# A change to a kernel

A Trainium2 kernel in raw Bass. Each change is traced through the code before it is run; then its result is given, and at the end why.

## The inputs

From the reference program:

~~~python
D_MODEL = 2048
BATCH = 1
SEQ = 512
DEPTH = 1
GRID_W = 64
CTX_LEN = 256
EPS = 1e-6
A_HEADS = 8
A_DK = 128
A_DV = 128
A_W = A_HEADS * A_DV
A_CONV = 5
A_CHUNK = 64
B_HEADS = 8
B_KV = 2
B_HD = 128
B_W = B_HEADS * B_HD
Q_BLOCK = 128
ROPE_THETA = 10000.0
CONV_CH = 2 * A_HEADS * A_DK + A_W
IN_COLS = 2 * A_HEADS * A_DK + 2 * A_W + 4 * A_HEADS + 2 * B_W + 2 * B_KV * B_HD + 2 * D_MODEL
kernel_name = 'hybrid_gdn_gqa_dit_block'
_drawn_inputs = setup_inputs
def setup_inputs(seed: int = 0) -> dict:
    key = jax.random.key(seed)
    ks = jax.random.split(key, 18)
    f32 = jnp.float32
    nrm = lambda k, shape, s: jax.random.normal(k, shape, f32) * s
    dt = jnp.exp(jax.random.uniform(ks[9], (DEPTH, 2, A_HEADS), f32,
                                    minval=float(np.log(1e-3)), maxval=float(np.log(1e-1))))
    return {
        'x': nrm(ks[0], (BATCH, SEQ, D_MODEL), 1.0),
        'c': nrm(ks[1], (BATCH, D_MODEL), 1.0),
        'ctx': nrm(ks[2], (BATCH, CTX_LEN, D_MODEL), 1.0),
        'c_ctx': nrm(ks[3], (D_MODEL,), 1.0),
        'w_mod': nrm(ks[4], (DEPTH, D_MODEL, 3 * D_MODEL), 0.5 * D_MODEL ** -0.5),
        'b_mod': nrm(ks[5], (DEPTH, 3 * D_MODEL), 0.01),
        'norm_w': 1.0 + nrm(ks[6], (DEPTH, D_MODEL), 0.02),
        'w_in': nrm(ks[7], (DEPTH, D_MODEL, IN_COLS), D_MODEL ** -0.5),
        'conv_w': nrm(ks[8], (DEPTH, A_CONV, CONV_CH), A_CONV ** -0.5),
        'a_log': jnp.log(jax.random.uniform(ks[10], (DEPTH, 2, A_HEADS), f32, minval=1.0, maxval=16.0)),
        'dt_bias': dt + jnp.log(-jnp.expm1(-dt)),
        'a_norm_w': 1.0 + nrm(ks[11], (DEPTH, A_DV), 0.02),
        'q_norm_w': 1.0 + nrm(ks[12], (DEPTH, B_HD), 0.02),
        'k_norm_w': 1.0 + nrm(ks[13], (DEPTH, B_HD), 0.02),
        'w_proj_a': nrm(ks[14], (DEPTH, A_W, D_MODEL), A_W ** -0.5),
        'w_proj_b': nrm(ks[15], (DEPTH, B_W, D_MODEL), B_W ** -0.5),
        'w_out': nrm(ks[16], (DEPTH, D_MODEL, D_MODEL), D_MODEL ** -0.5),
    }
def setup_inputs(seed=0):
    import zlib
    import numpy as np
    out = dict(_drawn_inputs(seed))
    spreads = {}
    factors = {'ctx': 5.595,
     'c_ctx': 4.62,
     'b_mod': 8.0,
     'norm_w': 8.0,
     'a_log': 2.847,
     'a_norm_w': 8.0,
     'q_norm_w': 8.0,
     'k_norm_w': 8.0}
    for name, (base, spread) in spreads.items():
        noise = np.random.default_rng([zlib.crc32(name.encode()), seed]).standard_normal(out[name].shape)
        drawn = base * np.exp(spread * noise) if base else spread * noise
        out[name] = __import__('jax').numpy.asarray(drawn.astype(out[name].dtype))
    for name, factor in factors.items():
        out[name] = (out[name] * factor).astype(out[name].dtype)
    return out
~~~

## The kernel

This version passes the check below. Parts that the changes do not touch are left out, as marked.

~~~python
from contextlib import ExitStack
import numpy as np
import concourse.bass as bass
from concourse import mybir
P = 128
DM = 2048
SEQ = 512
CTX = 256
TOK = SEQ + CTX
HEADS = 8
CONV = 5
KV = 2
HD = 128
KT = DM // P
LT = SEQ // P
CT = CTX // P
NT = LT + CT
# ... lines 18 to 23 left out
IDENT, LE, GE, GT, LT_, ONES, STAGE = 0, 128, 256, 384, 512, 640, 768
# ... lines 25 to 27 left out
def shape_constants():
# ... lines 29 to 38 left out
    assert consts.shape == (P, NCONST)
# ... lines 40 to 44 left out
def projection_plan():
    groups, pieces = [], []
    def group(kind, col, width, per_piece, **more):
        g = dict(kind=kind, col=col, width=width, first=len(pieces), **more)
# ... lines 49 to 60 left out
    for first, col, n in ((0, COL_AZ, 4), (8, COL_BZ, 4), (16, COL_BR, 16)):
        for j in range(n):
            group("gate", col + 256 * j, 256, 4, row=first + 2 * j)
    for j in (0, 1):
        group("bq", COL_BQ + 512 * j, 512, 2, half=j)
    for j in range(4):
        group("modg", 2 * DM + 512 * j, 512, 2, j=j)
    for j in range(8):
        for branch in (0, 1):
            g = dict(kind="merge", first=len(pieces), j=j, branch=branch)
# ... lines 71 to 77 left out
def scan_plan():
# ... lines 79 to 81 left out
    for step in range(NT):
        for half in range(2):
            lat, last = step >= CT, step == NT - 1
            pairs.append(dict(tiles=(fwd[step], bwd[step]), half=half, lat=lat, last=last, first=len(slots)))
# ... lines 86 to 95 left out
def build(nc, x, c, ctx, c_ctx, w_mod, b_mod, norm_w, w_in, conv_w, a_log, dt_bias, a_norm_w, q_norm_w,
# ... lines 97 to 99 left out
    GROUPS, PIECES = projection_plan()
    PAIRS, SLOTS = scan_plan()
    NP = len(PIECES)
    CONVS = [g for g in GROUPS if g["kind"] == "conv"]
    ITEMS = [dict(what=g["what"], head=2 * g["pair"] + j, g=gi, j=j) for gi, g in enumerate(CONVS) for j in (0, 1)]
    G_CONV0 = [g["kind"] for g in GROUPS].index("conv")
    G_AB = G_CONV0 + len(CONVS)
    MODS = [g for g in GROUPS if g["kind"] == "mod"]
    NM = MODS[-1]["last"] + 1
    MODGS = [gi for gi, g in enumerate(GROUPS) if g["kind"] == "modg"]
    G_BKV = G_AB + 1
    GATES = [gi for gi, g in enumerate(GROUPS) if g["kind"] == "gate"]
    BQS = [gi for gi, g in enumerate(GROUPS) if g["kind"] == "bq"]
    OUTS = [gi for gi, g in enumerate(GROUPS) if g["kind"] == "out"]
    N_GATE0 = GROUPS[GATES[0]]["first"]
    N_BQ0 = GROUPS[BQS[0]]["first"]
    N_MODG0 = GROUPS[MODGS[0]]["first"]
# ... lines 117 to 128 stand in the diff
        return range(n, n + MODG_STEPS[i % 8])
    X_AT = [1 + 4 * t for t in range(NT)]
    H_AT = [max(g["last"] + 2, X_AT[-1] + 5) for g in MODS if g["scale"]]
    def slot_at(n, q):
        i = 4 * (n - N_GATE0 - 1) + q
        return SLOTS[i] if N_GATE0 < n < N_BQ0 and i < len(SLOTS) else None
    base = 16512
    A_CONST, A_SMALL, A_RING = 0, 6688, 11104
    A_MASKS = 4 * NCONST
    assert A_MASKS + 1024 <= A_SMALL
    A_H = A_RING + 24576
    A_C = A_H + 65536
    A_G = A_C + 32768
    A_T = A_G + 65536
# ... lines 143 to 147 left out
    def small(name, shape):
# ... lines 149 to 152 left out
        assert small_top[0] <= A_RING, small_top[0] - A_RING
# ... lines 154 to 192 left out
    qT = at("qT", [P, HEADS, SEQ], G_Q)
    kTl = at("kT_latent", [P, HEADS, SEQ], G_K)
    vl = at("v_latent", [P, LT, 1024], G_V)
    kTc = at("kT_context", [P, HEADS, CTX], G_O)
    vc = at("v_context", [P, CT, 1024], G_O + 8192)
# ... lines 198 to 210 left out
    SS = at("states", [P, 2, HEADS, P], A_T)
    gst = [at(f"gate_stage{i}", [P, 512], A_T + 8192 + 2048 * i) for i in range(2)]
    o_acc = at("o_acc", [P, LT, 1024], G_O)
    bqr = at("bq_rows", [P, LT, 1024], A_C)
    kvr = at("kv_rows", [P, NT, 512], A_C + 16384)
    mrow_g = at("mod_gate_rows", [2, 512], A_T + 8192)
    sqj = at("square_out", [P, P], A_T + 12288)
    qhT = at("att_qT", [P, HEADS, SEQ], A_H)
    khT = at("att_kT", [P, KV, TOK], A_H + 16384)
    PTt = at("probsT", [P, NT, SEQ], A_H + 34816)
    atmp = [at(f"a_tmp{i}", [P, 512], A_C + 2048 * i) for i in range(2)]
# ... lines 222 to 229 left out
    a_lo = at("a_lo", [P, 8, SEQ], A_G + 16384, f32r)
# ... lines 231 to 242 left out
    with ExitStack() as stack:
        PS = stack.enter_context(nc.psum_tensor("psum", [P, 8 * 512], f32))
        sems = {}
        def S(name):
            if name not in sems:
                sems[name] = stack.enter_context(nc.semaphore(name))
            return sems[name]
        def bank(b, n=512, off=0):
            return PS[:, b * 512 + off:b * 512 + off + n]
        def bank4(b, w=128):
            return PS[:, b * 512:b * 512 + 4 * w].rearrange("p (u n) -> p u n", u=4)
        ident = consts[:, IDENT:IDENT + P]
# ... lines 255 to 271 left out
        def src_of(p):
            w = {"merge": (w_proj_a, w_proj_b)[p.get("branch", 0)], "out": w_out, "mod": w_mod, "modg": w_mod}.get(p["kind"], w_in)
# ... lines 274 to 283 left out
        def accs_free_needed(eng, gi):
            g = GROUPS[gi]
            if g["kind"] == "mod" and gi >= 2:
                eng.wait_ge(S("mod_rows"), gi - 1)
            if g["kind"] == "modg" and gi > MODGS[0]:
                eng.wait_ge(S("modg_cols"), MODGS.index(gi))
            if g["kind"] == "conv" and gi - G_CONV0 >= 2:
                eng.wait_ge(S("conv_raw"), 2 * (gi - G_CONV0 - 1))
            if g["kind"] == "ab":
                eng.wait_ge(S("v_evac"), 8)
            if g["kind"] == "bkv":
                eng.wait_ge(S("conv_raw"), 24)
            if g["kind"] == "gate":
                k = GATES.index(gi)
                if k < 2:
                    eng.wait_ge(S("kv_evac"), 2 * k + 2)
                else:
                    eng.wait_ge(S("gate_evac"), 2 * (k - 1))
            if g["kind"] == "bq":
# ... lines 303 to 308 stand in the diff
                if g["j"] >= 2:
                    eng.wait_ge(S("m_psum"), 2 * (g["j"] - 1))
            if g["kind"] == "out":
                k = g["j"]
                if k < 2:
                    eng.wait_ge(S("m_psum"), 14 + 2 * k)
                else:
                    eng.wait_ge(S("out_psum"), 4 * (k - 1))
        block = stack.enter_context(nc.Block())
        @block.sync
        def _(sp):
# ... lines 320 to 335 left out
                sp.wait_ge(S(f"out_dma{i}"), 16 * 4)
        @block.gpsimd
        def _(pool):
            for t in range(NT):
                if t >= 2:
                    pool.wait_ge(S("xt_ready"), 4 * (t - 1))
                src = x[0, t * P:(t + 1) * P, :] if t < LT else ctx[0, (t - LT) * P:(t - LT + 1) * P, :]
                pool.dma_start(xt[t % 2][:], src).then_inc(S(f"x_in{t % 2}"), 16)
            pool.dma_start(alog[:], a_log[0].rearrange("d h -> (d h)").partition_broadcast(P)).then_inc(S("alog_in"), 16)
            pool.dma_start(dtb[:], dt_bias[0].rearrange("d h -> (d h)").partition_broadcast(P)).then_inc(S("alog_in"), 16)
            pool.wait_ge(S("h_lo"), 2 * KT)
# ... lines 347 to 355 stand in the diff
                    m = (GT, LT_)[d]
                    mask = consts[:, m:m + P].unsqueeze(1).to_broadcast([P, 4, P])
                    if pi:
                        last_read = ("at", "gram")[not PAIRS[pi - 1]["lat"]]
                        pool.wait_ge(S(f"gd{d}"), [s["i"] for s in SLOTS if s["pair"] == pi - 1 and s["kind"] == last_read][0] + 1)
                    for part_t, g_t in ((GMH, g_hi), (GML, g_lo)):
# ... lines 362 to 367 stand in the diff
                    pool.memset(o_acc[:], 0.0).then_inc(S("oacc0"), 1)
                for d in (0, 1):
                    pool.wait_ge(S(f"gd{d}"), pr["first"] + 1)
                    m = (GE, LE)[d]
                    pool.tensor_tensor(DD[d][:], DD[d][:], consts[:, m:m + P].unsqueeze(1).to_broadcast([P, 4, P]),
                                       ALU.mult).then_inc(S(f"dmask{d}"), 1)
            for d in (0, 1):
                pool.wait_ge(S(f"gd{d}"), len(SLOTS))
            pool.dma_start(wrow[:, 0:P], q_norm_w[0].partition_broadcast(P)).then_inc(S("tab_in"), 16)
            pool.dma_start(wrow[:, P:2 * P], k_norm_w[0].partition_broadcast(P)).then_inc(S("tab_in"), 16)
            pool.dma_start(cs[:], rope_in.rearrange("(t p) n -> p t n", p=P)).then_inc(S("tab_in"), 16)
            for t in range(NT):
                pool.dma_start(kvr[:, t, :], kv_scr[t]).then_inc(S("kv_in"), 16)
            for i in range(2):
                pool.wait_ge(S(f"gate_spill{i}"), 16 * HEADS)
            def z_load(k):
                if k >= 2:
                    if k - 2 < HEADS:
                        pool.wait_ge(S("a_tmp"), k - 1)
                    else:
                        pool.wait_ge(S("b_tmp"), k - 1 - HEADS)
# ... lines 389 to 394 left out
            for k in range(HEADS + 2):
                z_load(k)
            for k in range(HEADS + 2, 2 * HEADS):
                z_load(k)
            pool.wait_ge(S("qt_ready"), HEADS)
# ... lines 400 to 419 left out
        def _(act):
# ... lines 421 to 425 left out
            def hi_part(n):
# ... lines 427 to 433 left out
                act.activation(part(whi[i % 2], p), part(place, p), ACT.Copy).then_inc(S("w_hi"), 1)
# ... lines 435 to 442 left out
            def x_columns(t):
                for q4 in range(4):
                    n = 4 * t + q4
                    act.wait_ge(S("xt_ready"), n + 1)
                    act.activation(xnT[:, 4 * q4:4 * q4 + 4, t * P:(t + 1) * P], bank4(n % 4), ACT.Copy).then_inc(
                        S("xt_evac"), 1)
            def h_hi_parts(j):
                for k in range(4 * j, 4 * j + 4):
                    act.wait_ge(S("h_ready"), k + 1)
                    act.activation(h_hi[:, k, :], xnT[:, k, 0:SEQ], ACT.Copy)
                    act.activation(hc_hi[:, k, :], xnT[:, k, SEQ:TOK], ACT.Copy).then_inc(S("h_hi"), 1)
            def conv_raw(ci):
# ... lines 455 to 461 left out
                b0 = 3 * (it["g"] % 2)
                lat = act.activation(rawc[ci % 2][:, 2:2 + SEQ], bank(b0 + it["j"]), ACT.Copy)
                if it["what"] == "q":
                    lat.then_inc(S("conv_raw"), 1)
                else:
                    act.activation(rawc[ci % 2][:, 518:774], bank(b0 + 2, 256, 256 * it["j"]), ACT.Copy).then_inc(
# ... lines 468 to 482 left out
            def gdn(slot):
                k, n, pr = slot["kind"], slot["n"], PAIRS[slot["pair"]]
                for d in (0, 1):
                    ps = bank4(4 + 2 * d + slot["i"] % 2)
                    done = S(f"gd{d}")
                    if k == "correct" and n == len(BLOCKS) - 1:
                        act.wait_ge(S(f"gy{d}"), slot["pair"] + 1)
                        for u in range(4):
                            col = unit_col(d, pr["tiles"][d], 4 * pr["half"] + u)
                            ins = act.activation(XX[d][:, u, :], YY[d][:, u, :], ACT.Copy, scale=betar[:, col:col + 1])
# ... lines 493 to 497 left out
                    elif k == "flip":
                        c0 = 64 * d
                        act.activation(XX[d][c0:c0 + 64, :, c0:c0 + 64], ps[c0:c0 + 64, :, c0:c0 + 64],
                                       ACT.Copy).then_inc(done, 1)
                    elif k == "at":
                        act.activation(YY[d][:], ps, ACT.Copy).then_inc(done, 1)
                    elif k == "z":
                        act.activation(ZZ[d][:], ps, ACT.Copy).then_inc(done, 1)
                    elif k == "kt":
                        for u in range(4):
                            h, tile = 4 * pr["half"] + u, pr["tiles"][d]
                            ins = act.activation(LL[d][:, u, :], ps[:, u, :], ACT.Copy,
                                                 scale=DEC[:, tile * 2 + d, 1, h:h + 1])
                        ins.then_inc(done, 1)
            def bq_rows(j):
# ... lines 513 to 519 stand in the diff
                squares[0] += 1
                act.wait_ge(S("qk_ssq"), squares[0])
            squares = [0]
            def modg_rows(k):
                act.wait_ge(S("w_used"), GROUPS[MODGS[k]]["last"] + 1)
                if k == 0:
                    for i in range(2):
                        act.wait_ge(S(f"gate_spill{i}"), 16 * len(GATES))
                else:
                    act.wait_ge(S("modg_cols_mm"), k)
                act.activation(mrow_g[:], bank(7)[0:2], ACT.Copy).then_inc(S("modg_rows"), 1)
            def q_squares(j):
                for t in range(LT):
                    for h in range(4):
                        square(16 * j + 4 * t + h, bqr[:, t, (4 * j + h) * P:(4 * j + h + 1) * P])
            def qk_std(step, a0, a1):
                act.wait_ge(S("qk_var"), step)
                act.activation(ssq_a[:, a0:a1], ssq_a[:, a0:a1], ACT.Sqrt).then_inc(S("qk_std"), 1)
            act.wait_ge(S("cols"), 2)
            act.activation(sc2[:].rearrange("p k v -> p v k"), cols[:, 0:32].rearrange("p (v k) -> p v k", v=2),
                           ACT.Silu).then_inc(S("silu_c"), 1)
            for n in range(N_MODG0):
                hi_part(n + 1)
                for t in range(NT):
                    if n == X_AT[t]:
                        x_square(t)
# ... lines 546 to 549 left out
                for gi, g in enumerate(MODS):
                    if n == g["last"] + 1:
# ... lines 552 to 554 left out
                        act.activation(mrow[:], bank(4 + gi % 2)[0:2], ACT.Copy).then_inc(S("mod_rows"), 1)
# ... lines 556 to 558 left out
                r = n - N_FIN
                if r == 0:
                    for d in (0, 1):
                        act.wait_ge(S(f"gd{d}"), len(SLOTS))
                if 0 <= r < LT:
                    for h in range(HEADS):
                        k = 8 * r + h
                        if k:
                            act.wait_ge(S("o_ssq"), k)
                        act.activation(sqj[:], o_acc[:, r, h * P:(h + 1) * P], ACT.Square,
                                       accum_out=ssq_o[:, k:k + 1]).then_inc(S("o_ssq"), 1)
# ... lines 570 to 575 stand in the diff
                            square(32 + 2 * t + kv, kvr[:, t, kv * P:(kv + 1) * P])
                    qk_std(1, 32, 44)
                if 7 <= r < 11:
                    for h in (2 * (r - 7), 2 * (r - 7) + 1):
                        act.wait_ge(S("a_tmp"), h + 1)
                        act.activation(a_hi[:, h, :], atmp[h % 2][:], ACT.Copy).then_inc(S("a_hi"), 1)
                if n == GROUPS[BQS[0]]["last"] + 1:
                    bq_rows(0)
                if n == GROUPS[BQS[0]]["last"] + 2:
                    q_squares(0)
                    qk_std(2, 0, 16)
# ... lines 587 to 593 left out
                if n == GROUPS[G_BKV]["first"] + 4:
                    act.wait_ge(S("w_used"), GROUPS[G_AB]["last"] + 1)
                    act.wait_ge(S("conv_done"), 24)
                    act.activation(ab_c[:, 0:SEQ], bank(6)[0:32], ACT.Copy)
                    act.activation(ab_c[:, SEQ:TOK], bank(7, 256, 256)[0:32], ACT.Copy).then_inc(S("ab_cols"), 1)
                if n == GROUPS[G_BKV]["first"] + 5:
                    act.wait_ge(S("ab_rows"), 1)
                    ab = bank(6, NT * 32).rearrange("p (t c) -> p t c", t=NT)
                    act.activation(beta[:].rearrange("p (t c) -> p t c", t=NT), ab[:, :, 0:16], ACT.Sigmoid).then_inc(
                        S("beta"), 1)
                    act.wait_ge(S("negabs"), 1)
                    ln(act.activation(ab_t[1][:], ab_t[1][:], ACT.Exp))
                    ln(act.activation(ab_t[2][:], ab_t[1][:], ACT.Ln, bias=1.0))
                    act.wait_ge(S("alog_in"), 32)
                    act.activation(alog[:], alog[:], ACT.Exp).then_inc(S("ab_exp"), 1)
# ... lines 609 to 614 stand in the diff
                if n == N_GATE0:
                    g = GROUPS[G_BKV]
                    for t in range(NT):
                        if t == 0:
                            act.wait_ge(S("w_used"), g["last"] + 1)
                            act.wait_ge(S("conv_done"), 24)
                            act.wait_ge(S("prep"), 1)
                        act.activation(kvst[t][:], bank(t), ACT.Copy).then_inc(S("kv_evac"), 1)
                    for t in range(NT):
                        act.wait_ge(S("kv_evac"), t + 1)
                        act.dma_start(kv_scr[t], kvst[t][:]).then_inc(S("kv_spill"), 16)
                for q in range(4):
# ... lines 627 to 630 left out
                    if q in (0, 2) and n and GROUPS[pg]["kind"] == "gate" and n - 1 == GROUPS[pg]["last"]:
# ... lines 632 to 634 left out
                        row = GROUPS[pg]["row"] + j
                        if j == 0:
                            act.wait_ge(S("w_used"), n)
                        if k == 0:
                            act.wait_ge(S("kv_spill"), 16 * NT)
                        if k >= 2:
                            act.wait_ge(S(f"gate_spill{k % 2}"), 16 * (k // 2))
                        act.activation(gst[k % 2][:], bank(2 * (GATES.index(pg) % 2) + j),
                                       ACT.Silu if row < 16 else ACT.Sigmoid).then_inc(S("gate_evac"), 1)
                        act.wait_ge(S("gate_evac"), k + 1)
                        act.dma_start(gate_scr[row], gst[k % 2][:]).then_inc(S(f"gate_spill{k % 2}"), 16)
            bq_rows(1)
# ... lines 647 to 655 stand in the diff
            def att_exp(i):
                act.wait_ge(S("negmax"), i + 1)
                if i >= 2:
                    act.wait_ge(S("pt_ready"), i - 1)
                act.activation(probs[i % 2][:], PS[:, (i % 2) * 1024:(i % 2) * 1024 + TOK], ACT.Exp,
                               bias=nmax[:, i:i + 1], scale=HD ** -0.5, accum_out=rsum[:, i:i + 1]).then_inc(
                    S("exp_done"), 1)
            att_exp(0)
            for i in range(32):
                if i % 8 == MODG_END:
# ... lines 666 to 672 left out
                act.activation(PTt[:, :, qt * P:(qt + 1) * P],
                               PS[:, 2048:2048 + TOK].rearrange("p (t n) -> p t n", t=NT), ACT.Copy).then_inc(
# ... lines 675 to 679 left out
                if qt == 2 and 3 <= h < 7:
                    q_columns(h + 1, 6)
                if qt == 1 and h >= 1:
                    act.wait_ge(S("b_tmp"), h)
                    act.activation(b_hi[:, h - 1, :], btmp[:], ACT.Copy).then_inc(S("b_hi"), 1)
            hi_part(N_MERGE0)
            hi_part(N_MERGE0 + 1)
            act.wait_ge(S("b_tmp"), HEADS)
            act.activation(b_hi[:, HEADS - 1, :], btmp[:], ACT.Copy).then_inc(S("b_hi"), 1)
            for n in range(N_MERGE0, NP):
                if n > N_MERGE0:
                    hi_part(n + 1)
                for j in (n - N_MERGE0 - 4,):
                    if j >= 0 and j % 4 == 0 and j // 4 < 8:
                        for jj in (0, 1):
                            m = 2 * (j // 4) + jj
                            act.wait_ge(S("m_tmp"), m + 1)
                            act.activation(m_hi[:, m, :], mtmp[2 * (m % 2)][:], ACT.Copy).then_inc(S("m_hi"), 1)
        @block.vector
        def _(dve):
# ... lines 700 to 774 left out
            def v_rows(ci):
# ... lines 776 to 779 left out
                dve.tensor_copy(vc[:, :, h * P:(h + 1) * P], bank(7, 256, 128).rearrange("p (t n) -> p t n", t=CT)).then_inc(
# ... lines 781 to 783 left out
            def gdn(slot):
                k, n, pr = slot["kind"], slot["n"], PAIRS[slot["pair"]]
                half = pr["half"]
                for d in (0, 1):
# ... lines 788 to 792 left out
                    if k == "gram":
                        dve.wait_ge(S(f"dmask{d}"), slot["pair"] + 1)
                        for u in range(4):
                            col = unit_col(d, tile, 4 * half + u)
# ... lines 797 to 801 left out
                    elif k == "couple":
# ... lines 803 to 822 left out
                        for e in (0, 1):
                            iv = odd1(ident, 1, d, e).unsqueeze(1).to_broadcast([P, 4, 64, 1])
                            yv = YY[d][:].rearrange("p u (b e s) -> p u b e s", e=2, s=1)[:, :, :, e, :]
                            if e == (0 if d else 1):
                                last = dve.tensor_tensor(yv, iv, PM[d][:].unsqueeze(3), ALU.subtract)
# ... lines 828 to 847 left out
                    elif k == "ks":
                        for u in range(4):
                            h = 4 * half + u
# ... lines 851 to 854 left out
                    elif k == "qs":
                        if slot["pair"] == 2 * CT:
                            dve.wait_ge(S("oacc0"), 1)
                        for u in range(4):
                            h = 4 * half + u
# ... lines 860 to 863 left out
                    elif k == "az":
                        o = o_acc[:, tile, 4 * half * P:(4 * half + 4) * P].rearrange("p (u n) -> p u n", u=4)
                        dve.tensor_tensor(o, ps, o, ALU.add).then_inc(done, 1)
                    elif k == "kz":
                        for u in range(4):
                            h = 4 * half + u
                            s = SS[:, d, h, :]
# ... lines 871 to 873 left out
            def out_rows(j):
                dve.wait_ge(S("w_used"), GROUPS[OUTS[j]]["last"] + 1)
# ... lines 876 to 892 left out
            def a_columns(h):
# ... lines 894 to 897 left out
                dve.scalar_tensor_tensor(out=atmp[h % 2][:], in0=bank(4 + h % 4), scalar=cols[:, 96:97], in1=zst[h % 2][:],
                                         op0=ALU.mult, op1=ALU.mult).then_inc(S("a_tmp"), 1)
# ... lines 900 to 903 left out
            def rope_tables():
                dve.wait_ge(S("tab_in"), 48)
                for w0, tab in ((0, qtab), (128, ktab)):
                    for hf in (0, 1):
                        wv = wrow[:, w0 + 64 * hf:w0 + 64 * hf + 64].unsqueeze(1).to_broadcast([P, LT, 64])
                        for sn in (0, 1):
                            ln(dve.tensor_tensor(tab[:, :, 128 * hf + 64 * sn:128 * hf + 64 * sn + 64],
                                                 cs[:, :, 64 * sn:64 * sn + 64], wv, ALU.mult))
# ... lines 912 to 920 left out
            def qk_var(count, a0, a1):
                dve.wait_ge(S("qk_ssq"), count)
                dve.tensor_scalar(ssq_a[:, a0:a1], ssq_a[:, a0:a1], 1.0 / P, EPS, ALU.mult, ALU.add).then_inc(
                    S("qk_var"), 1)
# ... lines 925 to 927 left out
            def q_tile(j, t):
                rv = bqr[:, t, 512 * j:512 * j + 512].rearrange("p (h n) -> p h n", h=4)
# ... lines 930 to 933 left out
            def k_tile(t):
                rv = kvr[:, t, 0:256].rearrange("p (h n) -> p h n", h=2)
# ... lines 936 to 939 left out
                else:
                    ins = dve.tensor_tensor(rv, rv, wrow[:, 128:256].unsqueeze(1).to_broadcast([P, 2, P]), ALU.mult)
                    ins.then_inc(S("k_ctx_rows"), 1)
# ... lines 943 to 947 left out
            for n in range(N_MODG0):
# ... lines 949 to 955 left out
                    if n == g["last"] + 2:
                        mod_columns(gi)
                for j in range(4):
                    if n == H_AT[j]:
                        h_columns(j)
                    if n == H_AT[j] + 1:
                        h_lo_parts(j)
                r = n - N_FIN
                if r == 4:
                    dve.wait_ge(S("o_ssq"), 32)
# ... lines 966 to 984 stand in the diff
                if n == GROUPS[BQS[0]]["last"] + 3:
                    qk_rstd(2, 0, 16)
                for t in range(LT):
                    if n == GROUPS[BQS[0]]["last"] + 4 + t:
                        q_tile(0, t)
                for gi, g in enumerate(CONVS):
                    e = n - g["last"]
                    if e in (1, 2):
                        conv(2 * gi + e - 1)
                    if e in (3, 4) and g["what"] == "v":
                        v_rows(2 * gi + e - 3)
                if n == GROUPS[G_BKV]["first"] + 5:
# ... lines 997 to 1016 left out
                    dve.scalar_tensor_tensor(out=v3(gdec), in0=v3(ab_t[0]), scalar=-1.0,
                                             in1=alog[:].unsqueeze(1).to_broadcast([P, NT, 16]),
                                             op0=ALU.mult, op1=ALU.mult).then_inc(S("g_ready"), 1)
                    dve.wait_ge(S("item_pe"), 24)
                    ln(dve.tensor_scalar(rk[:], bank(7, 48), EPS, None, ALU.add))
                    dve.tensor_scalar(rq[:], bank(7, 32, 48), EPS, None, ALU.add).then_inc(S("ssq_eps"), 1)
                    dve.wait_ge(S("ssq_std"), 1)
                    ln(dve.reciprocal(rk[:], rk[:]))
                    ln(dve.reciprocal(rq[:], rq[:]))
                    ln(dve.tensor_scalar(rq[:], rq[:], float(HD ** -0.5), None, ALU.mult))
                    v4 = lambda t: t[:].rearrange("p (t d h) -> p t d h", t=NT, d=2)
# ... lines 1028 to 1033 stand in the diff
                    ln(dve.tensor_copy(g_hi[:], gdec[:]))
                    dve.tensor_tensor(g_lo[:], gdec[:], g_hi[:].bitcast(f32), ALU.subtract).then_inc(S("prep"), 1)
                for q in range(4):
                    s = slot_at(n, q)
                    if s and s["kind"] not in ON_SCALAR:
                        gdn(s)
            def att_max(i):
                dve.wait_ge(S("sc_ready"), i + 1)
                ln(dve.reduce_max(nmax[:, i:i + 1], PS[:, (i % 2) * 1024:(i % 2) * 1024 + TOK], axis=AX.X))
                dve.tensor_scalar(nmax[:, i:i + 1], nmax[:, i:i + 1], -float(HD ** -0.5), None, ALU.mult).then_inc(
                    S("negmax"), 1)
            def b_parts(h):
                dve.wait_ge(S("pv_done"), h + 1)
                k = HEADS + h
# ... lines 1048 to 1052 left out
            for i in range(32):
# ... lines 1054 to 1059 left out
                if i % 8 == MODG_END:
                    modg_columns(i // 8)
                if i == 2:
                    qk_var(44, 16, 32)
                if i == 3:
                    qk_rstd(3, 16, 32)
                if i in (4, 6, 7, 8):
                    q_tile(1, (4, 6, 7, 8).index(i))
# ... lines 1068 to 1071 left out
            b_parts(HEADS - 1)
            for n in range(N_MERGE0, NP):
# ... lines 1074 to 1076 left out
                if e >= 4 and e % 4 == 0 and e // 4 <= 8:
                    j = e // 4 - 1
                    for jj in (0, 1):
                        m = 2 * j + jj
                        b0 = 4 * (j % 2)
# ... lines 1082 to 1086 left out
                        ln(dve.tensor_tensor(t0[:], bank(b0 + jj), gsig[m % 4][:, 0, :], ALU.mult))
                        dve.tensor_tensor(t1[:], bank(b0 + 2 + jj), gsig[m % 4][:, 1, :], ALU.mult).then_inc(
# ... lines 1089 to 1104 left out
        def _(pe):
            pe.wait_ge(S("const_in"), 16)
            pe.wait_ge(S("rows_in"), 96)
            pe.transpose(bank(7, 97), rows[:], ident[0:97, 0:97]).then_inc(S("rowsT"), 1)
            pe.transpose(bank(6, 120), crows[:], ident[0:120, 0:120]).then_inc(S("rowsT"), 1)
            def x_transposes(t):
                pe.wait_ge(S("xn"), t + 1)
                for q4 in range(4):
# ... lines 1113 to 1115 left out
                    for u in range(4):
                        k = 4 * q4 + u
                        ins = pe.transpose(bank4(n % 4)[:, u, :], xt[t % 2][:, k * P:(k + 1) * P], ident)
                    ins.then_inc(S("xt_ready"), 1)
            def mod_cols(rows_t, b, name, count):
                pe.wait_ge(S(f"{name}_rows"), count)
                for q in range(4):
                    ins = pe.transpose(bank(b, 2, 2 * q), rows_t[:, q * P:(q + 1) * P], ident[0:2, 0:2])
                ins.then_inc(S(f"{name}_cols_mm"), 1)
            def item_work(ci):
# ... lines 1126 to 1128 left out
                if it["what"] == "v":
                    if ci > 8:
                        pe.wait_ge(S("v_evac"), ci - 8)
                    for t in range(LT):
                        pe.transpose(bank4(6)[:, t, :], a[:, t * P:(t + 1) * P], ident)
                    for t in range(CT):
                        ins = pe.transpose(bank(7, P, 128 + t * P), a[:, 516 + t * P:516 + (t + 1) * P], ident)
# ... lines 1136 to 1144 left out
            def three(out_ap, lhs, rhs, first, last, shared=False):
                (lh, ll), (rh, rl) = lhs, rhs
                pe.matmul(out_ap, lh, rh, start=first, stop=False, skip_group_check=shared)
# ... lines 1148 to 1150 left out
            def gdn(slot):
                k, n, pr, i = slot["kind"], slot["n"], PAIRS[slot["pair"]], slot["i"]
                half = pr["half"]
                for d in (0, 1):
# ... lines 1155 to 1161 left out
                    if slot["pair"] == 0 and k == "ks":
                        pe.wait_ge(S("states0"), 1)
# ... lines 1164 to 1167 left out
                    for u in range(4):
                        h = 4 * half + u
# ... lines 1170 to 1188 left out
                        elif k == "couple" and n == 0:
                            ins = pe.transpose(ps[:, u, :], LL[d][:, u, :], ident)
# ... lines 1191 to 1196 left out
                        elif k == "flip":
                            ins = pe.transpose(ps[:, u, :], YY[d][:, u, :], ident)
                        elif k == "at":
                            ins = pe.transpose(ps[:, u, :], DD[d][:, u, :], ident)
                        elif k == "kt":
                            ins = pe.transpose(ps[:, u, :], kt, ident)
                        elif k == "ks":
                            ins = pe.matmul(ps[:, u, :], kt, SS[:, d, h, :], start=True, stop=True)
                        elif k == "z":
                            ins = pe.matmul(ps[:, u, :], XX[d][:, u, :], RR[d][:, u, :], start=True, stop=True)
                        elif k == "qs":
                            ins = pe.matmul(ps[:, u, :], qt, SS[:, d, h, :], start=True, stop=True)
# ... lines 1209 to 1213 left out
            def piece(n):
                p = PIECES[n]
                gi = p["g"]
                g = GROUPS[gi]
                first, last = n == g["first"], n == g["last"]
                ins = None
                if first:
                    accs_free_needed(pe, gi)
                kind = p["kind"]
                if whole[n]:
                    place, loaded, count = raw_of(n)
                    pe.wait_ge(loaded, count)
                    b0 = 4 + gi % 2 if kind == "mod" else 7
                    for kk in range(p["nk"]):
                        ins = pe.matmul(bank(b0)[0:2], sc2[:, p["k0"] + kk, :], part3(place, p)[:, kk, :],
                                        start=first and kk == 0, stop=last and kk == p["nk"] - 1)
# ... lines 1230 to 1234 left out
                for kk in range(p["nk"]):
                    k = p["k0"] + kk
                    st, sp_ = first and kk == 0, last and kk == p["nk"] - 1
# ... lines 1238 to 1241 left out
                    if kind in ("conv", "gate", "merge"):
                        src = (h_hi, h_lo)
                        b0 = 3 * ((gi - G_CONV0) % 2)
                        if kind == "gate":
                            b0 = 2 * (GATES.index(gi) % 2)
                        if kind == "merge":
                            src = ((a_hi, a_lo), (b_hi, b_lo))[p["branch"]]
                            b0 = 4 * (p["j"] % 2) + 2 * p["branch"]
                        for j in (0, 1):
                            w = (wh[:, kk, j * P:(j + 1) * P], wl[:, kk, j * P:(j + 1) * P])
                            ins = three(bank(b0 + j), w, (src[0][:, k, :], src[1][:, k, :]), st, sp_)
                        if kind == "conv" and g["what"] != "q":
                            for j in (0, 1):
                                w = (wh[:, kk, j * P:(j + 1) * P], wl[:, kk, j * P:(j + 1) * P])
                                ins = three(bank(b0 + 2, 256, 256 * j), w, (hc_hi[:, k, :], hc_lo[:, k, :]),
                                            st and j == 0, sp_, shared=True)
                        if kind == "gate":
                            if kk == p["nk"] - 1:
                                ins.then_inc(S("w_used"), 1)
                            s = slot_at(n, kk)
                            if s:
                                if s["i"] == 0:
                                    pe.wait_ge(S("prep"), 1)
                                    pe.wait_ge(S("triangles"), 2)
# ... lines 1266 to 1278 stand in the diff
                                l = (h_hi[:, k, t * P:(t + 1) * P], h_lo[:, k, t * P:(t + 1) * P])
                            else:
                                l = (hc_hi[:, k, (t - LT) * P:(t - LT + 1) * P], hc_lo[:, k, (t - LT) * P:(t - LT + 1) * P])
                            ins = three(bank(b0 + t), l, (wh[:, kk, :], wl[:, kk, :]), st, sp_)
                if kind == "ab":
                    for dst, (src_h, src_l) in ((bank(6), (h_hi, h_lo)), (bank(7, 256, 256), (hc_hi, hc_lo))):
                        for k in range(KT):
                            ins = three(dst[0:32], (wh[:, k, :], wl[:, k, :]), (src_h[:, k, :], src_l[:, k, :]),
                                        k == 0, k == KT - 1)
                if kind != "gate":
                    ins.then_inc(S("w_used"), 1)
            pe.wait_ge(S("silu_c"), 1)
            for n in range(N_MODG0):
                piece(n)
                for t in range(NT):
                    if n == X_AT[t] + 3:
                        x_transposes(t)
                for gi, g in enumerate(MODS):
                    if n == g["last"] + 1:
# ... lines 1298 to 1311 stand in the diff
                        pe.wait_ge(S("y_ready"), LT)
                    for h in (2 * (r - 6), 2 * (r - 6) + 1):
                        if h >= 4:
                            pe.wait_ge(S("a_tmp"), h - 3)
                        for t in range(LT):
                            ins = pe.transpose(bank4(4 + h % 4)[:, t, :], o_acc[:, t, h * P:(h + 1) * P], ident)
                        ins.then_inc(S("yt_ready"), 1)
                for gi, g in enumerate(CONVS):
                    e = n - g["last"]
                    if e in (3, 4):
                        item_work(2 * gi + e - 3)
                if n == GROUPS[G_BKV]["first"] + 4:
                    pe.wait_ge(S("ab_cols"), 1)
                    for t in range(NT):
                        ins = pe.transpose(bank(6, 32, 32 * t), ab_c[:, t * P:(t + 1) * P], ident[0:32, 0:32])
                    ins.then_inc(S("ab_rows"), 1)
                if n == GROUPS[G_BKV]["first"] + 6:
                    pe.wait_ge(S("g_ready"), 1)
                    sums = bank(6, NT * 2 * 24).rearrange("p (t d w h) -> p t d w h", d=2, w=3, h=8)
                    logs = gdec[:].rearrange("p (t d h) -> p t d h", d=2, h=8)
                    for d in (0, 1):
                        for w, m in enumerate(((LE, GT, ONES), (GE, LT_, ONES))[d]):
                            ins = pe.matmul(sums[:, :, d, w, :], consts[:, m:m + P], logs[:, :, d, :], start=True, stop=True)
                    ins.then_inc(S("cum"), 1)
            def q_transposes(h, b):
                pe.wait_ge(S("q_rot"), LT if h < 4 else 2 * LT)
# ... lines 1338 to 1351 stand in the diff
                b = 2 * (i % 2)
                q = qhT[:, h, qt * P:(qt + 1) * P]
                kv = h // (HEADS // KV)
                pe.matmul(bank(b), q, khT[:, kv, 0:512], start=True, stop=True)
                pe.matmul(bank(b + 1, 256), q, khT[:, kv, 512:TOK], start=True, stop=True).then_inc(S("sc_ready"), 1)
            scores(0)
            for i in range(32):
                if i < 31:
                    scores(i + 1)
                h, qt = divmod(i, 4)
                for n in modg_pieces(i):
                    piece(n)
                if i % 8 == MODG_END:
# ... lines 1365 to 1371 left out
                for t in range(NT):
                    ins = pe.transpose(PS[:, 2048 + t * P:2048 + (t + 1) * P], probs[i % 2][:, t * P:(t + 1) * P], ident)
                ins.then_inc(S("pt_ready"), 1)
                if qt == 3:
# ... lines 1376 to 1378 left out
                    if 3 <= h < 7:
                        pe.wait_ge(S("qt_evac"), h + 2)
                    kv = h // (HEADS // KV)
                    for t in range(NT):
                        ins = pe.matmul(bank(6), kvr[:, t, 256 + kv * P:256 + (kv + 1) * P], PTt[:, t, :],
                                        start=(t == 0), stop=(t == NT - 1))
                    ins.then_inc(S("pv_done"), 1)
            for n in range(N_MERGE0, NP):
                if n in (N_MERGE0, N_MERGE0 + 2):
                    pe.wait_ge(S("a_lo" if n == N_MERGE0 else "b_lo"), HEADS)
                piece(n)
                if n == N_MERGE0 + 1:
                    pe.wait_ge(S("pt_evac"), 32)
                    pe.wait_ge(S("b_tmp"), HEADS)
                    pe.wait_ge(S("modg_cols"), 4)
                    for k in range(KT):
                        pe.wait_ge(S("gcb"), k + 1)
                        pe.matmul(bank(4 + k // 4, P, (k % 4) * P), gcb[k % 4][:], ident, start=True, stop=True).then_inc(
# ... lines 1397 to 1409 left out
~~~

## The check

Each version is built for the chip and then run in the instruction-level simulator with its race detector on. The run must end, and the outputs must be finite and agree with the reference within bounds. A version can fail by a data race, a semaphore race, a deadlock, NaN or inf, wrong values, a read of memory that it has not written, or a refusal by the build. The simulator fills memory that was never written with NaN and refuses most reads of bytes that still belong to an earlier tile.

## Change 1, to the kernel above

~~~diff
--- before.py
+++ after.py
@@ -117,12 +117,12 @@
     N_MERGE0 = GROUPS[MODGS[-1]]["last"] + 1
     N_OUT0 = GROUPS[OUTS[0]]["first"]
     N_FIN = N_GATE0 + 1 + -(-len(SLOTS) // 4)
-    assert N_FIN + 13 <= N_BQ0, N_FIN - N_BQ0
+    assert N_FIN + 15 <= N_BQ0, N_FIN - N_BQ0
     whole = [p["kind"] in ("mod", "modg") for p in PIECES]
     parts_made = np.cumsum([not w for w in whole]).tolist()
     SPLIT = [n for n in range(NP) if not whole[n]]
-    MODG_STEPS = (1, 1, 2, 1, 2, 1, 0, 0)
-    MODG_END = MODG_STEPS.index(0)
+    MODG_STEPS = (2, 1, 1, 0, 2, 1, 1, 0)
+    MODG_END = len(MODG_STEPS) - 1
     assert sum(MODG_STEPS) == 8
     def modg_pieces(i):
         n = N_MODG0 + 8 * (i // 8) + sum(MODG_STEPS[:i % 8])
@@ -303,6 +303,8 @@
                 k = BQS.index(gi)
                 if k == 0:
                     eng.wait_ge(S("gate_evac"), 2 * len(GATES) - 2)
+                else:
+                    eng.wait_ge(S("a_tmp"), HEADS)
             if g["kind"] == "merge" and g["branch"] == 0:
                 if g["j"] == 1:
                     eng.wait_ge(S("grow_evac"), 4)
@@ -347,9 +349,7 @@
             for i in range(2):
                 pool.memset(rawc[i][:], 0.0).then_inc(S("pads"), 1)
             pool.wait_ge(S("prep"), 1)
-            pool.wait_ge(S("kv_spill"), 16 * NT)
             pool.wait_ge(S("w_used"), N_GATE0)
-            pool.memset(SS[:], 0.0).then_inc(S("states0"), 1)
             for pi, pr in enumerate(PAIRS):
                 for d in (0, 1):
                     col = unit_col(d, pr["tiles"][d], 4 * pr["half"])
@@ -362,6 +362,9 @@
                         ins = pool.tensor_tensor(part_t[d][:], mask,
                                                  g_t[:, col:col + 4].bitcast(f32).unsqueeze(2).to_broadcast([P, 4, P]), ALU.mult)
                     ins.then_inc(S(f"gm{d}"), 1)
+                if pi == 0:
+                    pool.wait_ge(S("kv_spill"), 16 * NT)
+                    pool.memset(SS[:], 0.0).then_inc(S("states0"), 1)
                 if pr["lat"] and not PAIRS[pi - 1]["lat"]:
                     for d in (0, 1):
                         pool.wait_ge(S(f"gd{d}"), pr["first"])
@@ -513,7 +516,7 @@
                 act.wait_ge(S("w_used"), GROUPS[BQS[j]]["last"] + 1)
                 act.wait_ge(S("a_lo"), HEADS)
                 for t in range(LT):
-                    act.activation(bqr[:, t, 512 * j:512 * j + 512], bank(t), ACT.Copy).then_inc(S("bq_evac"), 1)
+                    act.activation(bqr[:, t, 512 * j:512 * j + 512], bank(4 * j + t), ACT.Copy).then_inc(S("bq_evac"), 1)
             spills = [0]
             def square(i, src):
                 act.activation(sqj[:], src, ACT.Square, accum_out=ssq_a[:, i:i + 1]).then_inc(S("qk_ssq"), 1)
@@ -570,6 +573,7 @@
                 if r == 4:
                     act.wait_ge(S("o_var"), 1)
                     act.activation(ssq_o[:], ssq_o[:], ACT.Sqrt).then_inc(S("o_std"), 1)
+                if r == 11:
                     act.wait_ge(S("kv_in"), 16 * NT)
                     for t in range(NT):
                         for kv in range(KV):
@@ -609,6 +613,7 @@
                     act.wait_ge(S("ssq_eps"), 1)
                     ln(act.activation(rk[:], rk[:], ACT.Sqrt))
                     act.activation(rq[:], rq[:], ACT.Sqrt).then_inc(S("ssq_std"), 1)
+                if n == GROUPS[G_BKV]["first"] + 6:
                     act.wait_ge(S("cum"), 1)
                     act.activation(DEC[:].rearrange("p a b c -> p (a b c)"), bank(6, NT * 2 * 24), ACT.Exp).then_inc(
                         S("decays"), 1)
@@ -647,9 +652,9 @@
             def q_columns(h, b):
                 act.wait_ge(S("qt_ready"), h + 1)
                 act.activation(qhT[:, h, :], bank(b), ACT.Copy).then_inc(S("qt_evac"), 1)
-            for h in range(4):
-                q_columns(h, h)
             for kv in range(KV):
+                q_columns(2 * kv, 2 * kv)
+                q_columns(2 * kv + 1, 2 * kv + 1)
                 act.wait_ge(S("kt_ready"), kv + 1)
                 act.activation(khT[:, kv, :], PS[:, (4 + 2 * kv) * 512:(4 + 2 * kv) * 512 + TOK], ACT.Copy).then_inc(
                     S("kt_evac"), 1)
@@ -966,19 +971,21 @@
                     ln(dve.tensor_tensor(ssq_o[:], ssq_o[:], rq[:], ALU.mult))
                     ln(dve.tensor_tensor(ssq_o[:], ssq_o[:], rq[:], ALU.mult))
                     dve.tensor_scalar(ssq_o[:], ssq_o[:], 1.0 / P, EPS, ALU.mult, ALU.add).then_inc(S("o_var"), 1)
-                    qk_var(12, 32, 44)
                 if r == 5:
                     y_rows()
                 if r == 6:
+                    rope_tables()
+                if r == 11:
+                    qk_var(12, 32, 44)
+                if r == 12:
                     qk_rstd(1, 32, 44)
-                    rope_tables()
                 if 7 <= r < 11:
                     for h in (2 * (r - 7), 2 * (r - 7) + 1):
                         a_columns(h)
                     for h in (2 * (r - 7), 2 * (r - 7) + 1):
                         a_lo_part(h)
-                if 11 <= r < 13:
-                    for t in range(3 * (r - 11), 3 * (r - 11) + 3):
+                if 13 <= r < 15:
+                    for t in range(3 * (r - 13), 3 * (r - 13) + 3):
                         k_tile(t)
                 if n == GROUPS[BQS[0]]["last"] + 2:
                     qk_var(28, 0, 16)
@@ -1028,6 +1035,7 @@
                     rkb = rk[:].rearrange("p (t h) -> p t h", t=NT).unsqueeze(2).to_broadcast([P, NT, 2, 8])
                     ln(dve.tensor_tensor(v4(betar), v4(beta), rkb, ALU.mult))
                     ln(dve.tensor_tensor(v4(crow), v4(betar), rkb, ALU.mult))
+                if n == GROUPS[G_BKV]["first"] + 7:
                     dve.wait_ge(S("decays"), 1)
                     ln(dve.tensor_scalar(ngr[:].rearrange("p (a h) -> p a h", h=8), DEC[:, :, 0, :], -1.0, None, ALU.mult))
                     ln(dve.tensor_tensor(v4(ngr), v4(ngr), rkb, ALU.mult))
@@ -1266,13 +1274,11 @@
                                     pe.wait_ge(S("kv_evac"), NT)
                                 gdn(s)
                     elif kind in ("bkv", "bq", "out"):
-                        b0 = 4 * ((g["j"]) % 2) if kind == "out" else 0
+                        b0 = {"out": 4 * (g.get("j", 0) % 2), "bq": 4 * g.get("half", 0)}.get(kind, 0)
                         for t in range(NT if kind == "bkv" else LT):
                             if kind == "bq" and st:
                                 if gi == BQS[0] and t == 2:
                                     pe.wait_ge(S("gate_evac"), 2 * len(GATES))
-                                if gi == BQS[1]:
-                                    pe.wait_ge(S("bq_evac"), t + 1)
                             if kind == "out":
                                 l = (m_hi[:, k, t * P:(t + 1) * P], m_lo[:, k, t * P:(t + 1) * P])
                             elif t < LT:
@@ -1298,14 +1304,6 @@
                         if gi >= 2:
                             pe.wait_ge(S("mod_evac"), gi - 1)
                         mod_cols(mrow, 6 + gi % 2, "mod", gi + 1)
-                if n == GROUPS[BQS[0]]["first"] + 1:
-                    pe.wait_ge(S("k_ctx_rows"), CT)
-                    pe.wait_ge(S("a_tmp"), HEADS)
-                    for kv in range(KV):
-                        for t in range(NT):
-                            ins = pe.transpose(PS[:, (4 + 2 * kv) * 512 + t * P:(4 + 2 * kv) * 512 + (t + 1) * P],
-                                               kvr[:, t, kv * P:(kv + 1) * P], ident)
-                        ins.then_inc(S("kt_ready"), 1)
                 r = n - N_FIN
                 if 6 <= r < 10:
                     if r == 6:
@@ -1338,14 +1336,22 @@
                 for t in range(LT):
                     ins = pe.transpose(bank4(b)[:, t, :], bqr[:, t, h * P:(h + 1) * P], ident)
                 ins.then_inc(S("qt_ready"), 1)
-            pe.wait_ge(S("bq_evac"), 8)
+            pe.wait_ge(S("bq_evac"), 4)
             for h in range(4):
                 q_transposes(h, h)
-            pe.wait_ge(S("qt_evac"), 4)
-            pe.wait_ge(S("kt_evac"), KV)
+            pe.wait_ge(S("k_ctx_rows"), CT)
+            for kv in range(KV):
+                pe.wait_ge(S("bq_evac"), 6 + 2 * kv)
+                for t in range(NT):
+                    ins = pe.transpose(PS[:, (4 + 2 * kv) * 512 + t * P:(4 + 2 * kv) * 512 + (t + 1) * P],
+                                       kvr[:, t, kv * P:(kv + 1) * P], ident)
+                ins.then_inc(S("kt_ready"), 1)
             def scores(i):
                 h, qt = divmod(i, 4)
-                if i >= 2:
+                if i < 2:
+                    pe.wait_ge(S("qt_evac"), 2 * i + 2)
+                    pe.wait_ge(S("kt_evac"), i + 1)
+                else:
                     pe.wait_ge(S("exp_done"), i - 1)
                 if h >= 4 and qt == 0:
                     pe.wait_ge(S("qt_evac"), h + 1)
~~~

### Trace

1. The hunks, in order.
 - (a) The assert becomes `N_FIN + 15 <= N_BQ0`. `MODG_STEPS = (2, 1, 1, 0, 2, 1, 1, 0)` and `MODG_END` goes from 6 to 7.
 - (b) `accs_free_needed` makes the second bq group wait for `a_tmp` at 8.
 - (c) On Pool, the `SS` memset and its `kv_spill` wait move behind pair 0's GMH/GML writes.
 - (d) `bq_rows(j)` reads bank `4 * j + t`.
 - (e) The k squares and `qk_std(1, ...)` move from r=4 to r=11.
 - (f) ScalarE's `DEC` exp moves to bkv first+6.
 - (g) The q and k column evacuations interleave.
 - (h) VectorE: `qk_var` moves to r=11, `qk_rstd` to r=12 and the k tiles to r=13 and 14. `rope_tables` stays at r=6.
 - (i) VectorE's `decays` part moves to first+7.
 - (j) TensorE's bq bank is `4 * half` and the per-bank `bq_evac` wait goes.
 - (k) The k transposes leave the first bq group and go behind the q transposes.
 - (l) `scores` takes new waits.

2. (a) The sums before i%8 = 0..7 are 0,2,3,4,4,6,7,8. At i=0 the pieces are 0,1; at i=6 piece 7; at i=7 none. All eight precede the `MODG_END` block, since `for n in modg_pieces(i)` stands before it. Group 1 opens at i=8 and waits `modg_cols` 1, produced by VectorE in its trip 7. ScalarE's `modg_rows(0)` in trip 7 waits only for pieces already issued and for old spills. TensorE's trip 7 begins with `scores(8)`, needing `exp_done` 7, which is given in trip 5. No cycle appears. The last end falls at i=31, before the merge's `modg_cols` 4 wait.

3. Does the end at qt=3 meet the bank 6 products? The accumulation and `mrow_g` read are on bank 7. The bank that the transposed columns take is in left-out lines 1365 to 1371, so that one point stays open. With bank 7 nothing meets it: pv uses bank 6, PT banks 4 and 5, scores banks 0 to 3.

4. The assert: 24 gate groups of 16/4 = 4 pieces give 96 pieces, so `1 + ceil(S/4) + 15 <= 96` allows 320 slots, 26 per pair over 12 pairs. The slot list is left out. The printed kinds (gram, couple and correct per block, flip, at, z, kt, ks, qs, az, kz) with six or so blocks come to about 20 per pair, which would fit.

5. (b), (d), (j) The bq groups carry `half=j`, so half 0 uses banks 0 to 3 and half 1 banks 4 to 7; `.get(kind, 0)` leaves bkv at 0 and out at `4 * (j % 2)`. `bq_rows(1)` reads banks 4 to 7, the ones written. Are those free at half 1's first matmul? Their last readers are `a_columns(h)`, `bank(4 + h % 4)`, h=0..7; `.then_inc(S("a_tmp"), 1)` sits on the reading instruction, and 8 means all eight. VectorE does these at r=7..10, long before. The k transposes that formerly sat there are gone. The removed `bq_evac` wait guarded banks 0 to 3, which half 1 no longer writes. The half 0 waits (`gate_evac` minus 2, then all at t=2) still stand.

6. (k) After the loop TensorE waits `bq_evac` 4. ScalarE issues half 0's four copies first, so 4 means banks 0 to 3 are read out; `q_transposes(h, h)`, h=0..3, write those. `q_rot` LT comes from `q_tile(0, t)` at last+4..last+7, inside half 1's eight pieces. Next kv=0 waits 6, so half 1's t=0,1 (banks 4,5) are out; its writes run from 2048 to 2815, banks 4 and 5. Then kv=1 waits 8 and writes 3072 to 3839, banks 6 and 7. Same banks, so the counts fit. `k_ctx_rows` 2 comes from the last two k tiles, and the wait precedes the `kvr` reads.

7. (g), (l) ScalarE's order is q0, q1, kt0, q2, q3, kt1; each needs only TensorE work already issued before `scores(0)`. `scores(0)` writes banks 0,1 and waits `qt_evac` 2 and `kt_evac` 1: q0, q1 and k head 0 are out. `scores(1)` writes banks 2,3 and waits 4 and 2. The first bank 7 modg matmul comes after `scores(1)` in trip 0, so `kt_evac` 2 has passed. PT's banks 4,5 are clear by `kt_evac` 1. `scores(2)` waits `exp_done` 1. Is `qhT` written over live h data at `A_H`? ScalarE got there through `bq_rows(1)`, which waits `w_used` of half 1's last piece, the last h reader.

8. (e), (h) The square counts: 12 for k at r=11, then 16 to 28, then 44, matching `qk_var(12)`, `(28)`, `(44)`. ScalarE at r=11 waits `qk_var` 1 from VectorE at r=11, which waits `qk_ssq` 12, already given. VectorE at r=12 waits `qk_std` 1, given in ScalarE's r=11. `hi_part(n+1)` stands at the head of the trip, so the weight chain is fed. k tiles: r=13 gives t=0,1,2 and r=14 gives t=3,4,5; `rope_tables` at r=6 and rstd at r=12 precede them. `sqj` at r=11 comes after `o_var`, itself after `o_ssq` 32.

9. (f), (i) TensorE gives `cum` at first+6 after `g_ready` from VectorE's first+5. ScalarE waits for it at first+6; VectorE waits `decays` at first+7. bkv has at least 7 pieces, or ScalarE's `prep` wait at `N_GATE0` would have blocked the passing code; 16 k-tiles split evenly then give 8 or 16, so first+7 comes before `N_GATE0`. `rkb` and `v4` are function locals set at first+5 and survive. Bank 6 gets no other write until the slots, and slot 0 waits `prep`.

10. (c) Pair 0's GMH/GML and the first slot's result no longer wait for `kv_spill`. Do these buffers lie over `kvst`, still being read by DMA? Their addresses are left out. `gst` at A_T+8192..12288 waits `kv_spill`, `SS` covers A_T..8192, and six 2048-byte tiles fill A_T..12288 exactly, which places `kvst` there by inference, apart from the scan buffers. The memset keeps its wait, and TensorE's pair 0 `ks` keeps `pe.wait_ge(S("states0"), 1)`. Pool's wait in the middle depends on ScalarE's copies at `N_GATE0`, which need no slot; the later `dmask0` follows it, so no cycle.

11. Weighing: no certain fault is met. The riskiest new accesses are half 1's banks 4 to 7, closed by the `a_tmp` 8 wait, and the k transposes, closed by `bq_evac` 6 and 8. What remains open is the unseen placement of GMH/GML and of the modg column bank. The forecast is a pass.

Verdict before the run: it passes the check (chance of passing: 85 in 100).

### Result

The version failed with a data race.

~~~text
RaceCondition: Single-core race (core 0)
READ(bq_rows_138) without proper synchronization with prior op WRITE(bq_rows_138) which is Activation instruction #772, but this READ is only synchronized with Activation instructions through #770.
Prior Instruction I-2979 : ACT Activation wait:S[a_lo]>=8 out=[dt.float32@bq_rows_138_set:[[4096, 128], [1, 512]]] in=[dt.float32@psum_set:[[4096, 128], [1, 512]], 0, 1, 0] func=ActivationFunctionType.Copy  update:S[bq_evac]++1
Current Instruction I-2986 : ACT Activation out=[dt.float32@square_out_141_set:[[128, 128], [1, 128]], dt.float32@ssq_a_68_set:[[44, 128], [1, 1]]] in=[dt.float32@bq_rows_138_set:[[4096, 128], [1, 128]], 0, 1, 0] func=ActivationFunctionType.Square  update:S[qk_ssq]++1
~~~

## Trying a fix

ScalarE Activation #772, the t=0 copy of `bq_rows`, writes `bqr` after its `a_lo` 8 wait; a later Square reads it, ordered on ScalarE only through #770. `q_squares` has no `bq_evac` wait, and program order on one engine does not count as completion. The failing pair is likely `bq_rows(0)` at last+1 and `q_squares(0)` at last+2. Before the change TensorE waited `bq_evac` 1 to 4 inside half 1's first piece, and its `w_used` then likely reached ScalarE through the left-out weight waits of `hi_part`. Deleting `pe.wait_ge(S("bq_evac"), t + 1)` cut that path; step 5 credited it with guarding banks only. A repair must order each copy before the squares that read it. ScalarE's own wait in `q_squares` does this directly for both halves, without restoring the stall on TensorE.

~~~diff
--- before.py
+++ after.py
@@ -533,4 +533,5 @@
                 act.activation(mrow_g[:], bank(7)[0:2], ACT.Copy).then_inc(S("modg_rows"), 1)
             def q_squares(j):
+                act.wait_ge(S("bq_evac"), 4 * j + 4)
                 for t in range(LT):
                     for h in range(4):
~~~

Half 0's squares wait `bq_evac` 4 and half 1's wait 8; ScalarE has issued exactly those copies by then, so neither wait can deadlock. VectorE's q tiles follow through `qk_ssq` and `qk_std`. No space or other count changes. The remaining risk is a fault that this one hid in the attention part, chiefly the left-out bank of the modg columns at the new `MODG_END` 7. The earlier scan part was already passed, so a pass is expected. Chance of passing: 84 in 100.

The patched version passed the check.

The run confirms that ScalarE's `bq_evac` wait ends the race and that nothing later fails; the patched version was not run on a chip. It cures the fault and undoes no line of the change. The `hi_part` link rests on left-out lines, and no run tested it. The claim that `q_squares(1)` finds "exactly those copies" issued also rested on a left-out call, but the run bears it out: with fewer than eight copies issued, ScalarE's own wait for `bq_evac` 8 could not have ended. Half 1's wait, likely already implied by `kt_ready` 2, was not tested alone.

## Why change 1 failed

The rule, taken from the message, is that program order on ScalarE does not order a read after a write's completion. In `square` the line `act.wait_ge(S("qk_ssq"), squares[0])` stands after the read and counts squares, not copies. Before the change half 1's `w_used`, behind TensorE's `bq_evac` waits, likely protected these reads.

For the chip it is unclear: the Trainium skill's VectorE page reports stale same-engine reads, but one intervening VectorE op removed them, and here at least three copies intervene.

The trace in hindsight. Step 5 went wrong. It closed the removed wait with "The removed `bq_evac` wait guarded banks 0 to 3, which half 1 no longer writes." That is right for PSUM, but it assumed that the wait had only one purpose.

Step 8 then counted the squares (12, 28, 44) against `qk_var` and never asked what orders `square`'s read of `bqr` after the copies. In the failing version `bq_rows(0)` at last+1 and `q_squares(0)` at last+2 are both on ScalarE, and the only printed `bq_evac` waits left are on TensorE behind the piece loop. In the printed lines no order remains for the reported pair; the patched version puts one into `q_squares`.

Step 6 relied on ScalarE issuing half 0's copies first to read `bq_evac` 4 as banks 0 to 3; that same-engine count stands, and neither run faults it.

To carry over. When a change removes or moves a wait, look for every access that relied on it, directly or through another engine's semaphore. Include accesses on the engine that made the awaited write, and find the semaphore that still orders each.
